# A change to a kernel

A Trainium2 kernel in raw Bass. Each change is traced through the code before it is run; then its result is given, and at the end why.

## The inputs

From the reference program:

~~~python
D_MODEL = 1024
BATCH = 1
SEQ = 256
DEPTH = 2
CONV_WIDTH = D_MODEL // 2
CONV_GROUPS = 8
CONV_KERNEL = 31
N_HEADS = 8
HEAD_DIM = 64
N_KV_HEADS = 2
GQA = N_HEADS // N_KV_HEADS
ATTN_WIDTH = N_HEADS * HEAD_DIM
KV_WIDTH = N_KV_HEADS * HEAD_DIM
MIX_WIDTH = CONV_WIDTH + ATTN_WIDTH
N_BRANCH = 3
IN_WIDTH = 2 * CONV_WIDTH + ATTN_WIDTH + 6 * KV_WIDTH + N_HEADS * N_BRANCH
CMP_BLOCK = 32
CMP_STRIDE = 16
CMP_HIDDEN = 256
SEL_BLOCK = 64
SEL_TOPK = 8
WINDOW = 512
Q_BLOCK = 128
FORCE_BONUS = 1e4
NEG_INF = -1e30
D_FF = 2816
N_EXPERTS = 8
TOP_K = 2
D_FF_EXPERT = 3584
N_DENSE = (DEPTH + 1) // 2
N_MOE = DEPTH // 2
EPS = 1e-6
kernel_name = "hymba_conformer_nsa_moe_block"
_drawn_inputs = setup_inputs
def setup_inputs(seed: int = 0) -> dict:
    key = jax.random.key(seed)
    ks = jax.random.split(key, 32)
    def nrm(k, shape, scale):
        return jax.random.normal(k, shape, jnp.float32) * scale
    L, Dh = DEPTH, HEAD_DIM
    return {
        "x": nrm(ks[0], (BATCH, SEQ, D_MODEL), 1.0),
        "attn_norm_g": 1.0 + nrm(ks[1], (L, D_MODEL), 0.02),
        "w_in": nrm(ks[2], (L, D_MODEL, IN_WIDTH), D_MODEL ** -0.5),
        "conv_dw_w": nrm(ks[3], (L, CONV_KERNEL, CONV_WIDTH), CONV_KERNEL ** -0.5),
        "conv_dw_b": nrm(ks[4], (L, CONV_WIDTH), 0.02),
        "conv_ln_g": 1.0 + nrm(ks[5], (L, CONV_WIDTH), 0.02),
        "conv_ln_b": nrm(ks[6], (L, CONV_WIDTH), 0.02),
        "q_norm_g": 1.0 + nrm(ks[7], (L, Dh), 0.02),
        "k_norm_g": 1.0 + nrm(ks[8], (L, N_BRANCH, Dh), 0.02),
        "cmp_pos_k": nrm(ks[9], (L, CMP_BLOCK, Dh), 0.1),
        "cmp_pos_v": nrm(ks[10], (L, CMP_BLOCK, Dh), 0.1),
        "cmp_k_w1": nrm(ks[11], (L, CMP_BLOCK * Dh, CMP_HIDDEN), (CMP_BLOCK * Dh) ** -0.5),
        "cmp_k_b1": nrm(ks[12], (L, CMP_HIDDEN), 0.02),
        "cmp_k_w2": nrm(ks[13], (L, CMP_HIDDEN, Dh), CMP_HIDDEN ** -0.5),
        "cmp_k_b2": nrm(ks[14], (L, Dh), 0.02),
        "cmp_v_w1": nrm(ks[15], (L, CMP_BLOCK * Dh, CMP_HIDDEN), (CMP_BLOCK * Dh) ** -0.5),
        "cmp_v_b1": nrm(ks[16], (L, CMP_HIDDEN), 0.02),
        "cmp_v_w2": nrm(ks[17], (L, CMP_HIDDEN, Dh), CMP_HIDDEN ** -0.5),
        "cmp_v_b2": nrm(ks[18], (L, Dh), 0.02),
        "w_out": nrm(ks[19], (L, MIX_WIDTH, D_MODEL), MIX_WIDTH ** -0.5),
        "ffn_norm_g": 1.0 + nrm(ks[20], (L, D_MODEL), 0.02),
        "dense_w1": nrm(ks[21], (N_DENSE, D_MODEL, D_FF), D_MODEL ** -0.5),
        "dense_w3": nrm(ks[22], (N_DENSE, D_MODEL, D_FF), D_MODEL ** -0.5),
        "dense_w2": nrm(ks[23], (N_DENSE, D_FF, D_MODEL), D_FF ** -0.5),
        "router_w": nrm(ks[24], (N_MOE, D_MODEL, N_EXPERTS), D_MODEL ** -0.5),
        "moe_w1": nrm(ks[25], (N_MOE, N_EXPERTS, D_MODEL, D_FF_EXPERT), D_MODEL ** -0.5),
        "moe_w3": nrm(ks[26], (N_MOE, N_EXPERTS, D_MODEL, D_FF_EXPERT), D_MODEL ** -0.5),
        "moe_w2": nrm(ks[27], (N_MOE, N_EXPERTS, D_FF_EXPERT, D_MODEL), D_FF_EXPERT ** -0.5),
    }
def setup_inputs(seed=0):
    import zlib
    import numpy as np
    out = dict(_drawn_inputs(seed))
    spreads = {}
    factors = {'q_norm_g': 2.689,
     'k_norm_g': 4.149,
     'cmp_pos_k': 3.113,
     'cmp_k_b1': 8.0,
     'cmp_k_b2': 6.557,
     'cmp_v_b1': 2.822,
     'cmp_v_b2': 3.737}
    for name, (base, spread) in spreads.items():
        noise = np.random.default_rng([zlib.crc32(name.encode()), seed]).standard_normal(out[name].shape)
        drawn = base * np.exp(spread * noise) if base else spread * noise
        out[name] = __import__('jax').numpy.asarray(drawn.astype(out[name].dtype))
    for name, factor in factors.items():
        out[name] = (out[name] * factor).astype(out[name].dtype)
    return out
~~~

## The kernel

This version passes the check below. Parts that the changes do not touch are left out, as marked.

~~~python
from contextlib import ExitStack
import concourse.bass as bass
from concourse import mybir
P = 128
BANK = 512
ALU = mybir.AluOpType
ACT = mybir.ActivationFunctionType
F32 = mybir.dt.float32
F32R = mybir.dt.float32r
I32 = mybir.dt.int32
AX_X = mybir.AxisListType.X
NEG = -1e30
EPS = 1e-6
def hymba_trunk(nc, x, w_in, cmp_k_w1, cmp_v_w1, w_out, dense_w1, dense_w3, dense_w2,
                moe_w1, moe_w3, moe_w2, small, rows, router, out):
    S, D = x.shape
# ... lines 17 to 21 left out
    CMP_BLOCK, CMP_STRIDE = 32, 16
    NCMP = (S - CMP_BLOCK) // CMP_STRIDE + 1
# ... lines 24 to 27 left out
    E, FE = moe_w1.shape[0], moe_w1.shape[2]
    NT = S // P
    KD = D // P
# ... lines 31 to 39 left out
    FCH = FE // BANK
    FB = BANK // P
    PAIR = 2
# ... lines 43 to 48 left out
        at += n
    NSM = at
    assert small.shape[2] == NSM
    SLOTS, SLOT, PIECE, RAW, SPLIT = 4, 8 * BANK, 4 * BANK, 7, 3
    DG = 2 * P
    NDG = FD // DG
    assert FD % DG == 0
    stream = []
    for l in range(L):
        stream += [("win", l, 0), ("win", l, 1), ("win", l, 3), ("win", l, 4), ("win", l, 2)]
        stream += [("cmp", l, 0), ("cmp", l, 1), ("wout", l, 0), ("wout", l, 1)]
        if l == 0:
            stream += [("d1", 0, 0), ("d3", 0, 0)]
            for g in range(1, NDG):
                stream += [("d1", 0, g), ("d3", 0, g), ("d2", 0, g - 1)]
            stream += [("d2", 0, NDG - 1)]
    slots = [key for key in stream if key[0][0] != "d"]
    pieces = [key for key in stream if key[0][0] == "d"]
    slot_of = {key: n for n, key in enumerate(slots)}
    halved = [key for key in slots if key[0] == "win" and key[2] < 2]
    turn_of = {key: len([o for o in slots[:n + 1] if o not in halved and slot_of[o] % SLOTS == n % SLOTS])
               for n, key in enumerate(slots)}
    piece_of = {key: n for n, key in enumerate(pieces)}
    BASE = len(pieces)
    expert_stream = [("e1", 0, 0), ("e1", 0, 1), ("e3", 0, 0), ("e3", 0, 1)]
    for c in range(1, FCH):
        expert_stream += [("e1", c, 0), ("e1", c, 1), ("e3", c, 0), ("e3", c, 1), ("e2", c - 1, 0), ("e2", c - 1, 1)]
    expert_stream += [("e2", FCH - 1, 0), ("e2", FCH - 1, 1)]
    XS = len(expert_stream)
    xplace = {key: m for m, key in enumerate(expert_stream)}
# ... lines 79 to 87 stand in the diff
        at = [0]
        for kind in KIND:
            at.append(at[-1] + (big if kind is BIG_UNIT else small))
        return at, big
    PIECES, SPLITS, LANDED = tally(XS, 2 * XS), tally(XS, 0), tally(16 * XS // RAW, 32 * XS // RAW)
    CHUNKS, BIG_CHUNKS, SMALL_CHUNKS = tally(FCH, FCH), tally(FCH, 0), tally(0, FCH)
    ONE, TWO, FOUR, XS_ADDS = tally(1, 1), tally(2, 2), tally(4, 4), tally(0, 2)
    SEL_AT = [0]
    for pair in range(TURNS):
        SEL_AT.append(SEL_AT[-1] + sum(NT * (1 if KIND[PAIR * pair + h] is BIG_UNIT else 2) for h in range(PAIR)))
    ctx = ExitStack()
    with ctx:
        def sb(name, shape, dt=F32):
            return ctx.enter_context(nc.sbuf_tensor(name, shape, dt))
        def sem(name):
            return ctx.enter_context(nc.semaphore(name))
        ring = sb("ring", [P, SLOTS * SLOT])
        SHIFT = 16
        assert SHIFT * 4 == 64
        scratch_phase = ExitStack()
        scratch = scratch_phase.enter_context(nc.sbuf_tensor("scratch", [P, 2 * SPLIT * PIECE + 2 * SHIFT], F32))
        scratch_phase.close()
        w_split = sb("w_split", [P, 2 * SPLIT * PIECE + 2 * SHIFT], F32R)
        x_sb = sb("x_sb", [P, NT, D])
        hn = sb("hn", [P, NT, D])
        hT = sb("hT", [P, KD, S])
        par = sb("par", [P, L, NSM])
        rows_sb = sb("rows_sb", [33, rows.shape[1]])
        router_sb = sb("router_sb", [P, KD, E])
        ident = sb("ident", [P, P])
        before = sb("before", [P, P])
# ... lines 119 to 139 left out
        rank_at = sb("rank_at", [P, E])
        half_ms = rv[:, 6:8, :]
        pos_tab = sb("pos_tab", [P, NT, PASSES * E + PAIR])
# ... lines 143 to 215 left out
        xe_hi = sb_e("xe_hi", [P, KD, PAIR * CAP], F32R)
        xe_lo = sb_e("xe_lo", [P, KD, PAIR * CAP], F32R)
        actT_hi, actT_lo = sb_e("actT_hi", [P, 2, BANK], F32R), sb_e("actT_lo", [P, 2, BANK], F32R)
        ye_hi, ye_lo = sb_e("ye_hi", [P, D], F32R), sb_e("ye_lo", [P, D], F32R)
        sel = sb_e("sel", [P, NT, PAIR * CAP], F32R)
# ... lines 221 to 274 left out
        hback_psum, h_hi_ready, h_split = sem("hback_psum"), sem("h_hi_ready"), sem("h_split")
        sg_ready, act_ready = sem("sg_ready"), sem("act_ready")
        actT_psum, actT_hi_ready, actT_ready = sem("actT_psum"), sem("actT_hi_ready"), sem("actT_ready")
        xs_ready, small_actT_ready, order_ready = sem("xs_ready"), sem("small_actT_ready"), sem("order_ready")
        sel_ready, selT_psum, selT_ready = sem("sel_ready"), sem("selT_psum"), sem("selT_ready")
        xe_psum, xe_ready = sem("xe_psum"), sem("xe_ready")
# ... lines 281 to 320 left out
        def nth(j, counts, n):
            at, each = counts
            if j is None:
                return n
            if isinstance(j, int):
                return at[j] + n
            pair, h = j
            return pair * (PAIR * each) + (at[UNITS] + h * each + n)
        def nth_pair(pair, n):
            if isinstance(pair, int):
                return pair * (2 * QB) + n
            return pair * (2 * QB) + (TURNS * (2 * QB) + n)
        def selected(pair):
            if isinstance(pair, int):
                return SEL_AT[pair + 1]
            return pair * (NT * PAIR) + (SEL_AT[TURNS] + NT * PAIR)
        def wait_raw(eng, t, j=None):
            eng.wait_ge(piece_arrived[t % RAW], nth(j, LANDED, 16 * (t // RAW + 1)))
        def freed(u, m):
            n = PIECES[0][u] + m - RAW
            v = max(o for o in range(UNITS) if PIECES[0][o] <= n)
            if KIND[v] is BIG_UNIT:
                return w_lo_ready, nth(v, SPLITS, BASE + n - PIECES[0][v] + 1)
# ... lines 344 to 366 left out
        QB = KD // 2
        XE_PART = ((0, 0), (0, 1), (1, 0), (1, 1), (0, 2), (0, 3), (1, 2), (1, 3))
        XE_BANK = (1, 3, 7, 0, 2, 1, 3, 7)
        XE_AFTER = {5: 1, 6: 2, 7: 3}
        HBACK_BANK, POS_BANK, COUNT0 = (3, 4, 6, 5), 1, 32
        PASS = E // PAIR
        block = ctx.enter_context(nc.Block())
        @block.sync
        def _(sp):
# ... lines 376 to 413 left out
            def stream_big(u):
                w = weights(0 if u == 0 else expert_at(COLUMN[u]))
# ... lines 416 to 422 left out
            def stream_small(u):
                w = [weights(expert_at(COLUMN[u] + a)) for a in range(2)]
# ... lines 425 to 430 left out
            for unit in range(1, UNITS):
                if KIND[unit] is BIG_UNIT:
                    stream_big(unit)
                else:
                    stream_small(unit)
            sp.wait_ge(trips_ready, 1)
            more = sp.value_load(trips_i[0:1, 0:1], min_val=0, max_val=PASS)
            with sp.If(more > 0):
                sp.wait_ge(w_used, BASE + PIECES[0][UNITS])
                with sp.Fori(0, E) as j:
                    w = weights(j)
                    for m, (kind, c, half) in enumerate(expert_stream):
                        sp.wait_ge(w_lo_ready, j * XS + (BASE + SPLITS[0][UNITS] + m - RAW + 1))
                        fetch(w, m, kind, c, half)
            for q in range(NT * NH):
                n, i = divmod(q, NT)
                sp.wait_ge(token_added, q + 1)
                sp.dma_start(out[i * P:(i + 1) * P, n * BANK:(n + 1) * BANK],
                             x_sb[:, i, n * BANK:(n + 1) * BANK]).then_inc(stored, 16)
            sp.wait_ge(stored, 16 * NT * NH)
        @block.gpsimd
        def _(pl):
            nc.gpsimd.memset(ident[:], 0.0).then_inc(const_step, 1)
            nc.gpsimd.memset(ones[:], 1.0).then_inc(const_step, 1)
            nc.gpsimd.memset(causal[:], 0.0).then_inc(const_step, 1)
            nc.gpsimd.memset(cmask[:], 1.0).then_inc(const_step, 1)
            nc.gpsimd.memset(cneg[:], 0.0).then_inc(const_step, 1)
            nc.gpsimd.memset(group_mean[:], 1.0 / HD).then_inc(const_step, 1)
            nc.gpsimd.memset(minus_half[:], -0.5).then_inc(const_step, 1)
            nc.gpsimd.memset(before[:], 1.0).then_inc(const_step, 1)
            nc.gpsimd.iota(iota_f[:], pattern=[[1, P]], base=0, channel_multiplier=0,
# ... lines 462 to 468 stand in the diff
            pl.wait_ge(const_step, 12)
            nc.gpsimd.memset(tie[:, 0:1], float(16 * S * E)).then_inc(tie_ready, 1)
            nc.gpsimd.affine_select(out=ident[:], in_=ident[:], compare_op=ALU.not_equal, fill=1.0, base=0,
                                    pattern=[[-1, P]], channel_multiplier=1).then_inc(const_ready, 1)
            nc.gpsimd.affine_select(out=causal[:, P:], in_=causal[:, P:], compare_op=ALU.is_ge, fill=NEG, base=0,
                                    pattern=[[-1, P]], channel_multiplier=1).then_inc(const_ready, 1)
            for m, fill in ((cmask, 0.0), (cneg, NEG)):
                nc.gpsimd.affine_select(out=m[:], in_=m[:], compare_op=ALU.is_ge, fill=fill,
                                        base=-(CMP_BLOCK - 1), pattern=[[P, NT], [-CMP_STRIDE, NCMP]],
                                        channel_multiplier=1).then_inc(const_ready, 1)
            nc.gpsimd.affine_select(out=before[:], in_=before[:], compare_op=ALU.is_ge, fill=0.0, base=-1,
                                    pattern=[[1, P]], channel_multiplier=-1).then_inc(const_ready, 1)
            for n, p0 in enumerate((0, HD)):
                pl.wait_ge(const_ready, 5 + n)
                blk = group_mean[p0:p0 + HD, HD - p0:2 * HD - p0]
                nc.gpsimd.memset(blk, 0.0).then_inc(const_ready, 1)
            pl.wait_ge(const_ready, 7)
            nc.gpsimd.memset(u[:, :, 0:PAD], 0.0).then_inc(pads_ready, 1)
            nc.gpsimd.memset(cp[:], 0.0).then_inc(pads_ready, 1)
            nc.gpsimd.memset(kcT[:], 0.0).then_inc(pads_ready, 1)
            for l in range(L):
                def norm(m):
                    for i in range(NT):
                        pl.wait_ge(ms_ready, NT * m + i + 1)
                        nc.gpsimd.tensor_tensor(rms[:, i:i + 1], ss[:, i:i + 1], minus_half[:, 0:1],
                                                ALU.pow).then_inc(rms_ready, 1)
                def squares(h):
                    pl.wait_ge(centred_ready, 2 * l + h + 1)
                    part = slice(2 * h, 2 * h + 2)
                    nc.gpsimd.tensor_tensor(u[:, part, PAD:], y[:, part, :], y[:, part, :],
# ... lines 499 to 540 left out
        def _(sc):
# ... lines 542 to 558 left out
            def high_part(t, j=None):
                wait_raw(sc, t, j)
                if t >= SPLIT:
                    if isinstance(j, int) and t < BASE + SPLIT and j > 0 and KIND[j - 1] is SMALL_UNIT:
                        sc.wait_ge(w_used, nth(j - 1, PIECES, t - SPLIT + 1))
                    else:
                        sc.wait_ge(w_used, nth(j, PIECES, t - SPLIT + 1))
# ... lines 566 to 775 left out
            def gathered(pair, q):
                sc.wait_ge(xe_psum, nth_pair(pair, q + 1))
                low, k = XE_PART[q]
                nc.scalar.copy((xe_hi, xe_lo)[low][:, 2 * k:2 * k + 2, :],
                               bank[XE_BANK[q]][:].rearrange("p (k s) -> p k s", k=2)).then_inc(xe_ready, 1)
            def scaled_high(j):
                sc.wait_ge(w_used, nth(j, PIECES, BASE))
                sc.wait_ge(selT_ready, nth(j, TWO, 0))
# ... lines 784 to 786 left out
            def own_slots(j):
                sc.wait_ge(selT_psum, nth(j, ONE, 1))
                nc.scalar.copy(selT[:], bank[7][:, 0:S]).then_inc(selT_ready, 1)
                nc.scalar.copy(slot_weight[:], bank[7][:, S:S + 1]).then_inc(selT_ready, 1)
            def silu(j, c):
                if c >= 2:
                    sc.wait_ge(act_ready, nth(j, CHUNKS, c - 1))
                nc.scalar.activation(sg[:, c % 2, :], bank[c % 2][:], ACT.Silu).then_inc(sg_ready, 1)
            def big_expert(j, following, first=False):
                def actT_high(c):
                    sc.wait_ge(actT_psum, nth(j, CHUNKS, c + 1))
                    nc.scalar.copy(actT_hi[:, c % 2, :], bank[4][:]).then_inc(actT_hi_ready, 1)
                done = SPLIT if first else 0
                for c in range(FCH):
                    e1_end = xplace["e1", c, 1]
                    while done <= min(e1_end + SPLIT, XS - 1):
                        high_part(BASE + done, j)
                        done += 1
                        if done == xplace["e3", 0, 0] + 1:
                            scaled_high(j)
                    if c >= 1:
                        actT_high(c - 1)
                    sc.wait_ge(w_used, nth(j, PIECES, BASE + e1_end + 1))
                    silu(j, c)
                    if c == 3:
                        own_slots(j)
                while done < xplace["e2", FCH - 1, 0]:
                    high_part(BASE + done, j)
                    done += 1
                if following is not None:
                    for q in range(3):
                        gathered(following, q)
# ... lines 819 to 825 stand in the diff
                scaled_high(u)
                for c in range(FCH):
                    sc.wait_ge(w_used, nth(u, PIECES, BASE + 2 * xplace["e1", c, 1] + 2))
                    silu(u, c)
                    if c >= 1:
# ... lines 831 to 847 stand in the diff
                for q in range(3):
                    gathered(TURNS, q)
                with sc.Fori(0, PASS) as pair:
                    nc.scalar.activation(cstat[:, 1:2], ones[:, 0:1], ACT.Silu)
                    for q in range(3, 2 * QB):
                        gathered(pair, q)
                    big_expert((pair, 0), None)
                    big_expert((pair, 1), pair + 1)
                for q in range(3, 2 * QB):
                    gathered(TURNS + PASS, q)
            scaled_high((more, 0))
        @block.vector
        def _(dv):
            steps = [0]
            def link(ins):
                steps[0] += 1
                ins.then_inc(dve_step, 1)
                dv.wait_ge(dve_step, steps[0])
            V = nc.vector
            def p_(l, name, i=0, n=1):
                return par[:, l, col[name] + i:col[name] + i + n]
            dv.wait_ge(const_ready, 7)
            dv.wait_ge(pads_ready, 3)
            def mean_square(m, i):
                dv.wait_ge(ss_ready, NH * (NT * m + i + 1))
                V.tensor_scalar(ss[:, i:i + 1], half_ms[:, i, 0:1], half_ms[:, i, 1:2], EPS, ALU.add,
                                ALU.add).then_inc(ms_ready, 1)
            def scaled_rows(m, i):
                dv.wait_ge(rms_ready, NT * m + i + 1)
                V.tensor_scalar(hn[:, i, :], x_sb[:, i, :], rms[:, i:i + 1], None, ALU.mult).then_inc(hn_ready, 1)
# ... lines 878 to 895 left out
            def gained(m, i, h=None):
                l, ffn = divmod(m, 2)
                gain = p_(l, "ffn_g" if ffn else "attn_g", 0, KD)
                for h in range(2) if h is None else (h,):
# ... lines 900 to 908 left out
            def low_part(t, j=None):
                dv.wait_ge(w_hi_ready, nth(j, SPLITS, t + 1))
# ... lines 911 to 1245 left out
            link(V.tensor_tensor(perm[:], rank[:].unsqueeze(1).to_broadcast([P, E, E]),
                                 rank_at[:].unsqueeze(2).to_broadcast([P, E, E]), ALU.is_equal))
# ... lines 1248 to 1252 left out
            def chosen_slots(column, slots):
                for i in range(NT):
                    V.tensor_scalar(sel[:, i, slots], iota_f[:, 0:slots.stop - slots.start],
                                    pos_tab[:, i, bass.ds(column, 1)], None, ALU.is_equal).then_inc(sel_ready, 1)
            def select(pair):
                for h in range(PAIR):
                    if not isinstance(pair, int):
                        chosen_slots(pair * PAIR + (E + h), slice(h * CAP, (h + 1) * CAP))
                    elif KIND[PAIR * pair + h] is BIG_UNIT:
                        chosen_slots(COLUMN[PAIR * pair + h], slice(h * CAP, (h + 1) * CAP))
                    else:
                        for a in range(2):
                            chosen_slots(COLUMN[PAIR * pair + h] + a, half_slots(2 * h + a))
            select(0)
# ... lines 1267 to 1294 left out
            def scaled_low(j):
                dv.wait_ge(selT_ready, nth(j, TWO, 0))
                for n in range(NH):
                    dv.wait_ge(ye_hi_ready, nth(j, TWO, n + 1))
# ... lines 1299 to 1302 left out
            def add_back(j, done=added):
                for q, b in enumerate(BACK):
                    n, i = divmod(q, NT)
                    dv.wait_ge(back_psum, nth(j, FOUR, q + 1))
                    add_to_x(b, i, n).then_inc(done, 1)
            def gated(j, c, e3_used):
                dv.wait_ge(sg_ready, nth(j, CHUNKS, c + 1))
                dv.wait_ge(w_used, e3_used)
                V.tensor_tensor(act[:, c % 2, :], sg[:, c % 2, :], bank[2 + c % 2][:], ALU.mult).then_inc(act_ready, 1)
            def big_expert(j, following, first=False):
                def actT_low(c):
                    dv.wait_ge(actT_hi_ready, nth(j, BIG_CHUNKS, c + 1))
                    V.tensor_tensor(actT_lo[:, c % 2, :], bank[4][:], actT_hi[:, c % 2, :].bitcast(F32),
                                    ALU.subtract).then_inc(actT_ready, 1)
                done = SPLIT if first else 0
                for c in range(FCH):
                    e1_end = xplace["e1", c, 1]
                    while done <= min(e1_end + SPLIT, XS - 1):
                        low_part(BASE + done, j)
                        done += 1
                        if done == xplace["e3", 0, 0] + 1:
                            scaled_low(j)
                    if c >= 1:
                        actT_low(c - 1)
                    if done < XS:
                        low_part(BASE + done, j)
                        done += 1
                    gated(j, c, nth(j, PIECES, BASE + xplace["e3", c, 1] + 1))
                    if c == 0 and not first:
                        add_back(j)
                    if c == 1 and isinstance(j, int) and j % PAIR == 0 and KIND[j + 1] is SMALL_UNIT:
                        whole_tokens(j + 1)
                    if c == 3 and following is not None:
                        dv.wait_ge(selT_psum, nth(j, ONE, 1))
                        select(following)
                while done <= xplace["e2", FCH - 1, 0]:
                    low_part(BASE + done, j)
                    done += 1
                actT_low(FCH - 1)
                low_part(BASE + xplace["e2", FCH - 1, 1], j)
            def whole_tokens(u):
                for half in range(2):
                    dv.wait_ge(xe_ready, nth_pair(u // PAIR, (half + 1) * QB))
# ... lines 1346 to 1352 stand in the diff
                for c in range(FCH):
# ... lines 1354 to 1364 stand in the diff
                for h in range(PAIR):
                    chosen_slots(E + h, slice(h * CAP, (h + 1) * CAP))
                with dv.Fori(0, PASS) as pair:
                    big_expert((pair, 0), None)
                    big_expert((pair, 1), pair + 1)
            scaled_low((more, 0))
            add_back((more, 0), token_added)
        @block.tensor
        def _(pe):
            T = nc.tensor
            pe.wait_ge(const_ready, 7)
            def keep_busy(b, n):
                for _ in range(n):
                    T.transpose(bank[b][:, 0:P], ident[:], ident[:])
            def transpose_rows(m, i, h=None):
                pe.wait_ge(hn_ready, NT * m + i + 1)
                for h in range(2) if h is None else (h,):
                    for k in range(4):
                        last = T.transpose(bank[TR_BANK[m % 2][2 * i + h]][:, k * P:(k + 1) * P],
                                           hn[:, i, (4 * h + k) * P:(4 * h + k + 1) * P], ident[:])
                    last.then_inc(hT_psum, 1)
            def product(dst, lhs, rhs, chunks, upper=None):
                for n, k in enumerate(chunks):
                    if upper and n == KD // 2:
                        pe.wait_ge(*upper)
                    last = T.matmul(dst, lhs(k), rhs(k), start=(n == 0), stop=(n == len(chunks) - 1))
                return last
            for l in range(L):
                if l > 0:
                    keep_busy(4, 12)
# ... lines 1395 to 1743 left out
                            first, end = g == 0 and f == 0, g == NDG - 1 and f == 1
                            c = slice(n * BANK, (n + 1) * BANK)
                            dst, r = bank[2 * n + i][:], slice(i * P, (i + 1) * P)
                            T.matmul(dst, dact_hi[:, g % 2, f, r], hi[:, f, c], start=first, stop=False)
                            T.matmul(dst, dact_hi[:, g % 2, f, r], lo[:, f, c], start=False, stop=False)
                            last = T.matmul(dst, dact_lo[:, g % 2, f, r], hi[:, f, c], start=False, stop=end)
                            if end and (n, i) == (NH - 1, 0):
                                last.then_inc(dense_done, 1)
                        last.then_inc(w_used, 1)
                    for g in range(NDG):
                        up("d1", g)
                        up("d3", g)
                        if g >= 1:
                            down(g - 1)
                    down(NDG - 1)
            keep_busy(2, 5)
            pe.wait_ge(chosen_ready, 1)
            chosen = rt[:, 5]
            T.matmul(bank[POS_BANK][:, COUNT0:COUNT0 + E], ones[:], chosen[:, 0, :], start=True, stop=False)
            T.matmul(bank[POS_BANK][:, COUNT0:COUNT0 + E], ones[:], chosen[:, 1, :], start=False, stop=True)
            T.matmul(bank[POS_BANK][:, 0:NT * E], before[:], chosen.rearrange("p i e -> p (i e)"), start=True,
                     stop=False).then_inc(back_psum, 4)
            T.matmul(bank[POS_BANK][:, E:2 * E], ones[:], chosen[:, 0, :], start=False, stop=True).then_inc(pos_psum, 1)
            def gather(q):
                (low, part), b = XE_PART[q], XE_BANK[q]
                src = (h_hi, h_lo)[low]
                for k in range(2):
                    kk = 2 * part + k
                    for i in range(NT):
                        last = T.matmul(bank[b][:, k * S:(k + 1) * S], src[:, i, kk * P:(kk + 1) * P],
                                        sel[:, i, :], start=(i == 0), stop=(i == NT - 1))
                last.then_inc(xe_psum, 1)
            keep_busy(2, 3)
            pe.wait_ge(sel_ready, NT * PAIR)
            pe.wait_ge(h_hi_ready, 4)
            for q in range(2 * QB):
                if q == 2:
                    pe.wait_ge(h_split, 4)
                if q in XE_AFTER:
                    pe.wait_ge(xe_ready, XE_AFTER[q])
                gather(q)
            def scatter(j):
                pe.wait_ge(selT_ready, nth(j, TWO, 0))
                for q, b in enumerate(BACK):
                    n, i = divmod(q, NT)
                    if i == 0:
                        pe.wait_ge(ye_lo_ready, nth(j, TWO, n + 1))
                    r, c = slice(i * P, (i + 1) * P), slice(n * BANK, (n + 1) * BANK)
                    T.matmul(bank[b][:], selT[:, r], ye_hi[:, c], start=True, stop=False)
                    T.matmul(bank[b][:], selT[:, r], ye_lo[:, c], start=False, stop=True).then_inc(back_psum, 1)
            def transposes(j, c, copied):
                pe.wait_ge(act_ready, nth(j, CHUNKS, c + 1))
                if c >= 1:
                    pe.wait_ge(*copied(c - 1))
                for k in range(FB):
                    last = T.transpose(bank[4][:, k * P:(k + 1) * P], act[:, c % 2, k * P:(k + 1) * P], ident[:])
                last.then_inc(actT_psum, 1)
            def own_slots(pair, own, columns):
                pe.wait_ge(sel_ready, selected(pair))
                for i in range(NT):
                    T.transpose(bank[7][:, i * P:(i + 1) * P], sel[:, i, own].bitcast(F32), ident[:])
                width = CAP // len(columns)
                for i in range(NT):
                    for a, column in enumerate(columns):
                        last = T.matmul(bank[7][a * width:(a + 1) * width, S:S + 1],
                                        sel[:, i, own.start + a * width:own.start + (a + 1) * width].bitcast(F32),
                                        wgt_tab[:, i, bass.ds(column, 1)], start=(i == 0), stop=(i == NT - 1))
                last.then_inc(selT_psum, 1)
            def big_expert(j, pair, h, column, following, first=False):
                own = slice(h * CAP, (h + 1) * CAP)
                def copied(c):
                    return actT_ready, nth(j, BIG_CHUNKS, c + 1)
                def split_piece(kind, c, half, k):
                    t = BASE + xplace[kind, c, half]
                    pe.wait_ge(w_lo_ready, nth(j, SPLITS, t + 1))
                    return split_views(t, k)
                def up(kind, c):
                    dst = bank[(0 if kind == "e1" else 2) + c % 2][:]
                    if kind == "e1" and c >= 2:
                        pe.wait_ge(act_ready, nth(j, CHUNKS, c - 1))
                    for half in range(2):
                        if h == 0 and kind == "e1" and c == 0:
                            pe.wait_ge(xe_ready, nth_pair(pair, (half + 1) * QB))
# ... lines 1827 to 1833 left out
                def down(c, half):
                    pe.wait_ge(*copied(c))
                    hi, lo = split_piece("e2", c, half, 2)
                    for k in range(2):
                        f = slice((2 * half + k) * P, (2 * half + k + 1) * P)
                        start, end = c == 0 and half == 0 and k == 0, c == FCH - 1 and half == 1 and k == 1
# ... lines 1840 to 1844 left out
                    last.then_inc(w_used, 1)
                up("e1", 0)
                up("e3", 0)
                if not first:
                    scatter(j)
                for c in range(1, FCH):
                    up("e1", c)
                    transposes(j, c - 1, copied)
                    if c == 1 and not first:
                        pe.wait_ge(added, nth(j, FOUR, -3))
                    up("e3", c)
                    if c == 1 and not first:
                        pe.wait_ge(added, nth(j, FOUR, 0))
                    if c == FCH - 1 and following is not None:
                        pe.wait_ge(sel_ready, selected(following))
                        pe.wait_ge(act_ready, nth(j, CHUNKS, FCH - 1))
                        pe.wait_ge(selT_ready, nth(j, TWO, 2))
                        gather(0)
                        gather(1)
                        gather(2)
                    down(c - 1, 0)
                    if c == FCH - 1:
                        transposes(j, c, copied)
                    down(c - 1, 1)
                    if c == 2:
                        own_slots(pair, own, (column,))
                if following is not None:
                    for q in range(3, 2 * QB):
                        if q in XE_AFTER:
                            pe.wait_ge(xe_ready, nth_pair(following, XE_AFTER[q]))
# ... lines 1875 to 1881 stand in the diff
                def arrived(kind, c, half, k):
                    ts = [BASE + 2 * xplace[kind, c, half] + a for a in range(2)]
                    for t in ts:
                        wait_raw(pe, t, u)
                    return [raw(t).rearrange("p (k n) -> p k n", k=k) for t in ts]
                def up(kind, c):
                    b = (0 if kind == "e1" else 2) + c % 2
                    if kind == "e1" and c >= 2:
                        pe.wait_ge(act_ready, nth(u, CHUNKS, c - 1))
                    for half in range(2):
                        if kind == "e1" and c == 0:
                            pe.wait_ge(xs_ready, nth(u, XS_ADDS, half + 1))
                        w = arrived(kind, c, half, 4)
                        for k in range(4):
                            kk = 4 * half + k
                            for a in range(2):
                                mm = T.matmul(bank[b][half_slots(a), :], xs[:, kk, half_slots(a)], w[a][:, k, :],
                                              start=(kk == 0), stop=(kk == KD - 1))
                                if k == 3:
                                    mm.then_inc(w_used, 1)
                def down(c, half):
                    pe.wait_ge(*copied(c))
                    w = arrived("e2", c, half, 2)
                    for k in range(2):
                        f0 = (2 * half + k) * P
                        start, end = c == 0 and half == 0 and k == 0, c == FCH - 1 and half == 1 and k == 1
                        for n in range(NH):
                            for a in range(2):
                                mm = T.matmul(bank[5 + n][half_slots(a), :],
                                              actT[:, c % 2, f0 + a * SMALL:f0 + (a + 1) * SMALL],
                                              w[a][:, k, n * BANK:(n + 1) * BANK], start=start, stop=end)
                                if k == 1 and n == NH - 1:
                                    mm.then_inc(w_used, 1)
                up("e1", 0)
                up("e3", 0)
                scatter(u)
                for c in range(1, FCH):
                    up("e1", c)
                    transposes(u, c - 1, copied)
                    if c == 1:
                        pe.wait_ge(added, nth(u, FOUR, -3))
# ... lines 1923 to 1942 stand in the diff
                pe.wait_ge(sel_ready, SEL_AT[TURNS] + NT * PAIR)
                pe.wait_ge(act_ready, UNITS * FCH)
                pe.wait_ge(selT_ready, UNITS * 2)
                for q in range(2 * QB):
                    if q in XE_AFTER:
                        pe.wait_ge(xe_ready, TURNS * (2 * QB) + XE_AFTER[q])
                    gather(q)
                with pe.Fori(0, PASS) as pair:
                    for h in range(PAIR):
                        big_expert((pair, h), pair, h, pair * PAIR + (E + h), pair + 1 if h else None)
                pe.wait_ge(xe_ready, (TURNS + PASS + 1) * (2 * QB))
            scatter((more, 0))
def kernel(**inputs):
    import numpy as np
    import concourse.bacc as bacc
    from concourse import mybir as mb
    from concourse.bass_utils import run_bass_kernel_spmd
    a = {name: np.asarray(v) for name, v in inputs.items()}
    B, S, D = a["x"].shape
    L, P = a["w_in"].shape[0], 128
    HD, KV, G = 64, 2, 4
    def cols(v):
        return v.reshape(L, -1, P).transpose(0, 2, 1)
    def both(v):
        return np.concatenate([v, v], axis=2).transpose(0, 2, 1)
    def positions(v):
        return v.reshape(L, -1, 2, HD).transpose(0, 2, 3, 1).reshape(L, P, -1)
    def second(v):
        return v.reshape(L, -1, P, HD).transpose(0, 2, 1, 3).reshape(L, P, -1)
    taps = a["conv_dw_w"].transpose(0, 2, 1)
# ... lines 1973 to 1998 left out
~~~

## The check

Each version is built for the chip and then run in the instruction-level simulator with its race detector on. The run must end, and the outputs must be finite and agree with the reference within bounds. A version can fail by a data race, a semaphore race, a deadlock, NaN or inf, wrong values, a read of memory that it has not written, or a refusal by the build. The simulator fills memory that was never written with NaN and refuses most reads of bytes that still belong to an earlier tile. The race detector takes semaphore waits and drains, with what follows from them, as order. Queue order serves between TensorE's matmuls and transposes, except in the row-tile case below; on another engine it does not order a compute instruction's write after an earlier compute instruction's read, whatever the distance. It also counts as data races, when nothing orders them, two engines on one PSUM bank and 32-partition quadrant, reads included; two matmuls from different row tiles of one tiling mode into one bank and quadrant; and two Pool instructions in which different Q7 cores both read or both write the same 16 partitions, the cores being counted from each operand's start partition. A wait on an engine's compute instruction covers its earlier compute instructions. Most reads of SBUF or PSUM bytes last written under another tensor's name are refused, padding included.

## Change 1, to the kernel above

~~~diff
--- before.py
+++ after.py
@@ -79,9 +79,9 @@
     assert E % PAIR == 0 and PAIR * CAP == S and XS % RAW == 0 and XS % SPLIT == 0 and BASE % SPLIT == 0
     SMALL = CAP // 2
     BIG_UNIT, SMALL_UNIT = ("big",), ("small",)
-    KIND = (BIG_UNIT, BIG_UNIT, SMALL_UNIT, BIG_UNIT, BIG_UNIT, SMALL_UNIT)
+    KIND = (BIG_UNIT, SMALL_UNIT, BIG_UNIT, BIG_UNIT, SMALL_UNIT, BIG_UNIT)
     UNITS, TURNS = len(KIND), len(KIND) // PAIR
-    COLUMN = (0, 1, 2, 4, 5, 6)
+    COLUMN = (0, 4, 1, 2, 6, 3)
     BIGS = KIND.count(BIG_UNIT)
     assert BIGS + 2 * (UNITS - BIGS) == E and UNITS % PAIR == 0 and E == 8
     def tally(big, small):
@@ -462,7 +462,7 @@
                            allow_small_or_imprecise_dtypes=True).then_inc(const_step, 1)
             nc.gpsimd.iota(eidx[:], pattern=[[0, NT], [1, E]], base=0, channel_multiplier=0,
                            allow_small_or_imprecise_dtypes=True).then_inc(const_step, 1)
-            nc.gpsimd.iota(rank_at[:], pattern=[[2, 2], [4, 2], [1, 2]], base=0, channel_multiplier=0,
+            nc.gpsimd.iota(rank_at[:], pattern=[[1, E]], base=0, channel_multiplier=0,
                            allow_small_or_imprecise_dtypes=True).then_inc(const_step, 1)
             nc.gpsimd.iota(tie[:], pattern=[[-1, E]], base=0, channel_multiplier=0,
                            allow_small_or_imprecise_dtypes=True).then_inc(const_step, 1)
@@ -819,7 +819,7 @@
                 high_part(BASE + xplace["e2", FCH - 1, 0], j)
                 actT_high(FCH - 1)
                 high_part(BASE + xplace["e2", FCH - 1, 1], j)
-            def small_pair(u):
+            def small_pair(u, following):
                 def small_actT(c):
                     sc.wait_ge(actT_psum, nth(u, CHUNKS, c + 1))
                     nc.scalar.copy(actT[:, c % 2, :], bank[4][:]).then_inc(small_actT_ready, 1)
@@ -831,17 +831,21 @@
                         small_actT(c - 1)
                     if c == 3:
                         own_slots(u)
+                if following is not None:
+                    for q in range(3):
+                        gathered(following, q)
                 small_actT(FCH - 1)
             for q in range(3):
                 gathered(0, q)
-            for u in range(UNITS):
-                if u % PAIR == 0:
+            for unit in range(UNITS):
+                if unit % PAIR == 0:
                     for q in range(3, 2 * QB):
-                        gathered(u // PAIR, q)
-                if KIND[u] is BIG_UNIT:
-                    big_expert(u, (u + 1) // PAIR if u % PAIR and u + 1 < UNITS else None, u == 0)
+                        gathered(unit // PAIR, q)
+                following = (unit + 1) // PAIR if unit % PAIR and unit + 1 < UNITS else None
+                if KIND[unit] is BIG_UNIT:
+                    big_expert(unit, following, unit == 0)
                 else:
-                    small_pair(u)
+                    small_pair(unit, following)
             sc.wait_ge(trips_ready, 1)
             more = sc.value_load(trips_i[0:1, 0:1], min_val=0, max_val=PASS)
             with sc.If(more > 0):
@@ -1346,7 +1350,7 @@
                     part = slice(None), slice(4 * half, 4 * half + 4), slice(u % PAIR * CAP, (u % PAIR + 1) * CAP)
                     V.tensor_tensor(xs[:, 4 * half:4 * half + 4, :], xe_hi[part].bitcast(F32),
                                     xe_lo[part].bitcast(F32), ALU.add).then_inc(xs_ready, 1)
-            def small_pair(u):
+            def small_pair(u, following):
                 if u % PAIR == 0:
                     whole_tokens(u)
                 scaled_low(u)
@@ -1354,11 +1358,15 @@
                     gated(u, c, nth(u, PIECES, BASE + 2 * xplace["e3", c, 1] + 2))
                     if c == 0:
                         add_back(u)
+                    if c == 3 and following is not None:
+                        dv.wait_ge(selT_psum, nth(u, ONE, 1))
+                        select(following)
             for unit in range(UNITS):
+                following = (unit + 1) // PAIR if unit % PAIR and unit + 1 < UNITS else None
                 if KIND[unit] is BIG_UNIT:
-                    big_expert(unit, (unit + 1) // PAIR if unit % PAIR and unit + 1 < UNITS else None, unit == 0)
+                    big_expert(unit, following, unit == 0)
                 else:
-                    small_pair(unit)
+                    small_pair(unit, following)
             more = dv.value_load(trips_i[0:1, 0:1], min_val=0, max_val=PASS)
             with dv.If(more > 0):
                 dv.wait_ge(selT_psum, UNITS)
@@ -1875,7 +1883,7 @@
                         gather(q)
                 down(FCH - 1, 0)
                 down(FCH - 1, 1)
-            def small_pair(u):
+            def small_pair(u, following):
                 own = slice(u % PAIR * CAP, (u % PAIR + 1) * CAP)
                 def copied(c):
                     return small_actT_ready, nth(u, SMALL_CHUNKS, c + 1)
@@ -1923,20 +1931,32 @@
                     up("e3", c)
                     if c == 1:
                         pe.wait_ge(added, nth(u, FOUR, 0))
+                    if c == FCH - 1 and following is not None:
+                        pe.wait_ge(sel_ready, selected(following))
+                        pe.wait_ge(act_ready, nth(u, CHUNKS, FCH - 1))
+                        pe.wait_ge(selT_ready, nth(u, TWO, 2))
+                        gather(0)
+                        gather(1)
+                        gather(2)
                     down(c - 1, 0)
                     if c == FCH - 1:
                         transposes(u, c, copied)
                     down(c - 1, 1)
                     if c == 2:
                         own_slots(u // PAIR, own, (COLUMN[u], COLUMN[u] + 1))
+                if following is not None:
+                    for q in range(3, 2 * QB):
+                        if q in XE_AFTER:
+                            pe.wait_ge(xe_ready, nth_pair(following, XE_AFTER[q]))
+                        gather(q)
                 down(FCH - 1, 0)
                 down(FCH - 1, 1)
             for unit in range(UNITS):
+                following = (unit + 1) // PAIR if unit % PAIR and unit + 1 < UNITS else None
                 if KIND[unit] is BIG_UNIT:
-                    big_expert(unit, unit // PAIR, unit % PAIR, COLUMN[unit], (unit + 1) // PAIR if unit % PAIR and unit + 1 < UNITS else None,
-                               unit == 0)
+                    big_expert(unit, unit // PAIR, unit % PAIR, COLUMN[unit], following, unit == 0)
                 else:
-                    small_pair(unit)
+                    small_pair(unit, following)
             pe.wait_ge(trips_ready, 1)
             more = pe.value_load(trips_i[0:1, 0:1], min_val=0, max_val=PASS)
             with pe.If(more > 0):
~~~

### Trace

1. The hunks, in order.
 - `KIND` becomes B S B B S B, and `COLUMN` becomes (0, 4, 1, 2, 6, 3).
 - The `rank_at` iota becomes `[[1, E]]`.
 - ScalarE `small_pair` takes `following` and copies gathers 0 to 2 (banks 1, 3, 7; `xe_psum`, `xe_ready`) before its last `small_actT`. Its unit loop passes `following`.
 - VectorE `small_pair` may call `select(following)` at c == 3 (`selT_psum`, `sel`, `sel_ready`). Its unit loop passes `following`.
 - TensorE `small_pair` gathers q 0 to 2 inside c == FCH-1 and q 3 to 7 before the last `down`. Its unit loop passes `following`.

2. Do ranks and columns still agree? The old pattern gave rank_at = 0,1,4,5,2,3,6,7, so the small columns 2, 3, 6, 7 held ranks 4 to 7. Now rank_at is 0..7, and the small units take columns 4, 5 and 6, 7, again ranks 4 to 7. The big units take columns 0, 1, 2, 3. All eight are covered once, and the assert gives 4 + 2*2 = 8. The iota writes E = 8 values into `[P, E]`. This closes.

3. Tallies. FCH = 3584/512 = 7 and XS = 4 + 6*6 + 2 = 42. PIECES starts are 0, 42, 126, 168, 210, 294, 336. In `freed(1, 0)`, n = 42 - 7 = 35, so v = 0, which is big, and the wait is on `w_lo_ready` for piece 35. The branch for a small v lies in lines left out. The transitions B to S and S to B are the only kinds that occur, and both existed before.

4. Does `high_part` wait correctly after a small unit? For j = 2 and j = 5 the wait is `nth(j - 1, PIECES, t - SPLIT + 1)`. That reaches the last three pieces before units 1 and 4, which belong to units 0 and 3, both big. The slots of `w_split` are then free. For the loop, j = (0, 0) waits `at[UNITS] + t - SPLIT + 1`, the last pieces of unit 5. Unit 5 is now big, so the count is right.

5. New gathers of unit 1 on TensorE, c = 6: `up` uses banks 0 and 2. `gather(0)` writes bank 1 and `gather(1)` bank 3, last read by silu 5 and gate 5. The wait `act_ready` at 7 + 6 = 13 covers both, since each gate waits on its silu. `gather(2)` writes bank 7, freed by `selT_ready` 4, after both ScalarE copies of unit 1. Then `gather(3)` writes bank 0 and `gather(4)` bank 2. `transposes(u, 6, copied)` has already waited for act 14, so silu 6 and gate 6 are finished. `gather(5)` to `gather(7)` reuse 1, 3, 7 after `xe_ready` 8+1, 8+2, 8+3. No bank clash.

6. Could these waits lock? ScalarE in unit 1 runs silu 6, then gathered 0 to 2, then `small_actT(6)`. TensorE issues gathers 0 to 2 after `up("e3", 6)`, needing `down(5)`'s copy only afterwards, and ScalarE made that copy before silu 6. `transposes(u, 6, copied)` needs copy 5 and gate 6, both reachable. Gathers 5 to 7 need ScalarE copies that need only gathers 0 to 2. `down(6, ...)` then needs `small_actT(6)`, whose `actT_psum` is already posted. Unit 2 begins with gathered(1, 3..7). No cycle.

7. Are `xe_hi` and `xe_lo` overwritten too early? Pair 0 is read by unit 0's matmuls and by `whole_tokens(1)` on VectorE. TensorE waits `sel_ready` for pair 1, which VectorE posts after `whole_tokens(1)`, and only then posts the `xe_psum` that ScalarE awaits. Unit 0's matmuls precede those gathers, and the Trainium skill says matmuls complete in program order. Closed.

8. `select(1)` at c == 3 of unit 1 rewrites `sel`. It waits `selT_psum` 2, posted by the last matmul of TensorE's `own_slots` at c == 2, which is earlier than chunk 3. Pair 0's readers are covered.

9. Counts of `sel_ready`: `SEL_AT` is built per pair. Pair 0 (B, S) gives 2 + 4 = 6, pair 1 gives 4, pair 2 (S, B) gives 4 + 2 = 6, so SEL_AT = 0, 6, 10, 16. `selected(1)` = 10 and `selected(2)` = 16 match. The loop waits 16 + 4 = 20, matching two more full-width choices.

10. Does the first gather use that tally too? It is preceded by the untouched line `pe.wait_ge(sel_ready, NT * PAIR)`, which is 4. Before the change pair 0 was B B, so `select(0)` posted exactly 2 + 2 = 4. Now it posts six: column 0 for i = 0, 1 into slots 0:CAP; column 4 for i = 0, 1 into the third quarter; column 5 for i = 0, 1 into the fourth quarter. The wait passes at the fourth, while increments 5 and 6 are outstanding.

11. What does `gather(0)` read? `sel[:, i, :]`, all PAIR*CAP = 256 slots, including the fourth quarter that writes 5 and 6 produce. Does another wait cover them? The next is `h_hi_ready` 4. Its producer is in lines left out; the hi halves of the other visible splits come from ScalarE (`actT_hi`, `xe_hi`), which has no printed wait on `sel_ready`. `h_split` is awaited only at q == 2, after gathers 0 and 1 are issued. `XE_AFTER` starts at q = 5. No printed line orders VectorE's last two `chosen_slots` before TensorE's read.

12. How would it surface? The two accesses are a VectorE write and a TensorE read of the same SBUF bytes with no wait between them, which is a data race whatever the timing. If the read really ran first it would meet bytes not yet written under `sel`. If `h_hi_ready` arrives late the values would be right, yet the accesses would still be unordered.

13. Remaining place: `whole_tokens(4)` at the start of unit 4 rewrites `xs`, last read by unit 1. VectorE has since waited on `w_used` of units 2 and 3. Unit 5 (h = 1) reads `xe` with TensorE already past `xs_ready`, which follows all eight `xe_ready`. Both close.

14. Weighing: the new small-unit gathers hold. The fault is the first wait of 4 against six writes of `sel`, met at the first expert gather. Only a hidden producer of `h_hi_ready` ordered after `select(0)` could cover it. A data race is the forecast.

Verdict before the run: it fails with a data race (chance of passing: 17 in 100).

### Result

The version failed with a data race.

~~~text
RaceCondition: Single-core race (core 0)
READ(sel) without proper synchronization with prior op WRITE(sel) which is DVE instruction #594, but this READ is only synchronized with DVE instructions through #593.
Prior Instruction I-5231 : DVE TensorScalarPtr out=[dt.float32r@sel_set+192:[[512, 128], [1, 64]]] in=[dt.float32@iota_f_set:[[128, 128], [1, 64]], dt.float32@pos_tab_set+5:[[36, 128], [1, 1]]] op0=AluOpType.is_equal reverse0=False op1=AluOpType.bypass reverse1=False apply_transpose=False is_tensor_scalar_addr=False is_scalar_tensor_tensor=False is_tensor_tensor_scan=False negate_second_output=False  update:S[sel_ready]++1
Current Instruction I-9323 :  PE Matmult wait:S[h_hi_ready]>=4 out=[dt.float32@bank1_set:[[512, 128], [1, 256]]] in=[dt.float32r@sel_set:[[512, 128], [1, 256]], dt.float32r@h_hi_set:[[2048, 128], [1, 128]]] start_tensor_calc=True stop_tensor_calc=False tile_size=(128, 128) tile_position=(0, 0) 
~~~

## Trying a fix

Steps 10 and 11 found it. Write #594, at sel+192 with pos_tab+5, is the fifth of `select(0)`; #593 is the fourth, where `NT * PAIR` stops. The wait has to count all six, which `selected(0)` gives; the loop's `NT * PAIR` covers full-width choices and stays.

~~~diff
--- before.py
+++ after.py
@@ -1783,5 +1783,5 @@
                 last.then_inc(xe_psum, 1)
             keep_busy(2, 3)
-            pe.wait_ge(sel_ready, NT * PAIR)
+            pe.wait_ge(sel_ready, selected(0))
             pe.wait_ge(h_hi_ready, 4)
             for q in range(2 * QB):
~~~

`selected(0)` is `SEL_AT[1]` = 6, so every write of `select(0)` precedes the first gather. VectorE posts all six in one printed call without a wait between them, so no lock is added. The remaining risk is a second fault hidden so far: the small units' new gathers, the left-out branch of `freed` for a small unit, or ring order at the new unit boundaries. The printed counts close, which favours a pass. Chance of passing: 80 in 100.

The patched version passed the check.

The pass confirms that with six increments awaited, the first expert gather is ordered after all of `select(0)`, and that no hidden fault follows in the simulator; the patched version was not run on a chip. The patch cures the fault. It gives up no part of the change and adds no order beyond what the read needs. The forecast's doubt about `freed` rested on a left-out branch. The printed lines show no other place to mend.

## Why change 1 failed

A read that needs several writes of another engine needs a wait that covers the last of them. That rule comes from the check's statement of what it takes as order. Before the change pair 0 was two big units, so `NT * PAIR` was exact. The Trainium skill's architecture overview calls unsynchronised access to the same memory a real hazard: a chip could gather with whatever bytes the last quarter of `sel` held before the fifth and sixth writes, though its timing might hide this.

The trace in hindsight. The forecast before the run was right, and for the real cause; steps 10 and 11 decided it.

Step 3 is false: "B to S and S to B are the only kinds that occur"; units 2 and 3 are both big, so B to B occurs too. Step 6 is false: "ScalarE made that copy before silu 6"; in the trip c = 6, `silu(u, c)` is issued first and `small_actT(5)` follows it. Neither changes the finding.

Step 3 left `freed` for a small v to unprinted lines, and step 11 the producer of `h_hi_ready`. The message does not name that producer, but it shows that the wait does not cover the fifth write. The patched version shows that the new small-unit gathers and the reordered units pass the check.

To carry over. When a change alters how many increments a producer posts before a read, recount every wait on that semaphore, including a constant such as `NT * PAIR` in a line that the change does not touch.
